# A change to a kernel

A Trainium2 kernel in Tile. Each change is traced through the code before it is run; then its result is given, and at the end why.

## The inputs

From the reference program:

~~~python
D_MODEL = 2048
BATCH = 1
SEQ = 512
DEPTH = 1
DEC_BATCH = 8
DEC_SEQ = 4
PAST_LEN = 2048
PAGE_SIZE = 128
A_HEADS = 8
A_KV_HEADS = 4
A_HEAD_DIM = 128
A_WIDTH = A_HEADS * A_HEAD_DIM
A_KV_WIDTH = A_KV_HEADS * A_HEAD_DIM
IDX_HEADS = 16
IDX_DIM = 64
TOPK_MAX = 256
Q_BLOCK = 128
ROPE_THETA = 10000.0
CHUNK = 128
B_GROUPS = 8
B_GROUP_DIM = 128
B_WIDTH = B_GROUPS * B_GROUP_DIM
N_MEM = 256
M_HEADS = 4
M_HEAD_DIM = 256
M_WIDTH = M_HEADS * M_HEAD_DIM
EPS = 1e-6
SPLIT_SIZES = (A_WIDTH, A_KV_WIDTH, A_KV_WIDTH, IDX_HEADS * IDX_DIM, IDX_DIM, IDX_HEADS, A_WIDTH,
               B_WIDTH, B_WIDTH, B_WIDTH,
               M_WIDTH, M_WIDTH,
               D_MODEL, D_MODEL, D_MODEL)
D_IN = sum(SPLIT_SIZES)
kernel_name = "hybrid_dsa_chunkmlp_memxattn_step"
_gather_rows = jax.vmap(lambda rows, idx: rows[idx])
_first_inputs = setup_inputs
_narrow_inputs = setup_inputs
~~~

The reference program's inputs, by name, type and shape:

~~~text
x_prompt: float32 [1, 512, 2048]
x_sample: float32 [8, 4, 2048]
cache_k: float32 [160, 128, 4, 128]
cache_v: float32 [160, 128, 4, 128]
cache_kidx: float32 [160, 128, 64]
cache_mem_k: float32 [8, 256, 4, 256]
cache_mem_v: float32 [8, 256, 4, 256]
page_table: int32 [8, 16]
mem_prompt: float32 [1, 256, 2048]
g_pre: float32 [2048]
w_in: float32 [2048, 15440]
g_q: float32 [128]
g_k: float32 [128]
g_mq: float32 [256]
g_mk: float32 [256]
g_mem: float32 [2048]
w_mem_kv: float32 [2048, 2048]
g_sgu: float32 [1024]
w_s: float32 [8, 128, 128]
b_s: float32 [8, 128]
w_pa: float32 [1024, 2048]
w_pb: float32 [1024, 2048]
w_pc: float32 [1024, 2048]
w_out: float32 [2048, 2048]
~~~

## The kernel

This version passes the check below. Parts that the changes do not touch are left out, as marked.

~~~python
from collections import deque
from contextlib import ExitStack
import concourse.bass as bass
import concourse.tile as tile
from concourse import mybir
from concourse._compat import with_exitstack
F32 = mybir.dt.float32
F32R = mybir.dt.float32r
BF16 = mybir.dt.bfloat16
I32 = mybir.dt.int32
U32 = mybir.dt.uint32
AF = mybir.ActivationFunctionType
OP = mybir.AluOpType
AX = mybir.AxisListType
PSUM = bass.MemoryType.PSUM
DRAM = bass.MemoryType.DRAM
D = 2048
KT = 16
TP = 512
NS = 32
T = TP + NS
TH = T // 2
EPS = 1e-6
MASKED = -2.0e38
TAKEN = -3.0e38
SA = 128.0 ** -0.5
SC = 256.0 ** -0.5
PW = 512
NRAW = 6
NW = 4
NZ = 3
NG = 5
SLACK = 0.1
R1, R2 = 16, 0
PM = 0.5
A1, A2, A3 = 2.0, 2.0, 3.0
C_AQ, C_AK, C_AV, C_AQI, C_AKI = 0, 1024, 1536, 2048, 3072
C_AG, C_BU, C_BV, C_BG, C_CQ, C_CG, C_RA, C_RB, C_RC = (
    3152, 4176, 5200, 6224, 7248, 8272, 9296, 11344, 13392)
class Engine:
    def __init__(self, flow, engine, key):
        self.flow, self.engine, self.key = flow, engine, key
    def __getattr__(self, op):
        f = getattr(self.engine, op)
        def call(*args, **kwargs):
            r = f(*args, **kwargs)
            self.flow.enter(self.key, op, args, kwargs)
            return r
        return call
class Flow:
    def __init__(self):
        self.t = dict.fromkeys(("pe", "act", "dve", "pool", "sp", "hwdge", "dma"), 0.0)
        self.ready, self.used, self.by, self.tags = {}, {}, {}, {}
        self.table, self.last = None, {}
    def tile(self, pool, shape, dt, name, tag=None, bufs=None):
        ap = pool.tile(shape, dt, name=name, tag=tag or name, bufs=bufs)
        tn = ap.tensor
        seen = self.tags.setdefault(tn.tag, [])
        n = bufs or tn.bufs or tn.tag_meta.bufs
        if len(seen) >= n:
            self.ready[tn.name] = self.used.get(seen[-n], 0.0)
        seen.append(tn.name)
        return ap
    def sooner(self, a, b, margin):
        now = self.t["pe"]
        return max(self.t[a], now) + margin <= max(self.t[b], now)
    def due(self, *aps):
        return max(self.ready.get(a.tensor.name, 0.0) for a in aps) + SLACK
    def part(self, ap, time):
        self.ready[ap.tensor.name] = time
    def enter(self, key, op, args, kwargs):
        aps = []
        for x in list(args) + list(kwargs.values()):
            if isinstance(x, bass.AP):
                aps.append(x)
            elif isinstance(x, bass.IndirectOffsetOnAxis):
                aps.append(x.ap)
        out = kwargs.get("out", args[0] if args else None)
        outs = [a for a in (out, kwargs.get("accum_out")) if isinstance(a, bass.AP)]
        ins = [a for a in aps if not any(a is o for o in outs)]
        start = self.t[key]
# ... lines 82 to 97 left out
        for a in ins:
            m = 1
            for d in a.shape[1:]:
                m *= d
            if key != "pe":
                n = max(n, m)
        if key == "pe":
            if op == "transpose":
                c = 0.109
# ... lines 107 to 110 left out
            else:
                c = max(n / 600, 0.03)
        elif "dma" in op:
            size = 4 * n * out.shape[0]
            if key == "pool":
                self.t[key] = start + 1.1
                start += 1.7
            else:
                self.t[key] = start + 0.05
                self.t["hwdge"] = max(start, self.t["hwdge"]) + 0.475
                start = self.t["hwdge"] + 0.65
            self.t["dma"] = max(start, self.t["dma"]) + size / 360e3
            end = self.t["dma"] + 1.0
            for a in aps:
                self.used[a.tensor.name] = max(self.used.get(a.tensor.name, 0.0), end)
            for a in outs:
                self.ready[a.tensor.name] = end
                self.by[a.tensor.name] = "dma"
            return
        elif key == "act":
            c = n / 1200 + (0.19 if "accum_out" in kwargs else 0.09)
            func = args[2] if op == "activation" else None
            if func in (AF.Exp, AF.Sigmoid) and func != self.table:
# ... lines 134 to 153 left out
    def log(self, *what):
        pass
    def _stall(self, side, main):
        pass
    def _awake(self, s):
        w = s[1]
        return w is None or (w() if callable(w) else w <= self.t["pe"] + 0.05)
    def _step(self, s):
        try:
            s[1] = next(s[0])
            return True
        except StopIteration:
            return False
    def run(self, main, side):
        side = [[g, None] for g in side]
        main = [main, None]
        while main or side:
# ... lines 171 to 183 left out
            if not moved:
                self._stall(side, main)
                times = [s[1] for s in side + ([main] if main else []) if not callable(s[1])]
                self.t["pe"] = max(self.t["pe"] + 0.05, min(times)) if times else self.t["pe"] + 0.5
                self.idle = getattr(self, "idle", 0) + (0 if times else 1)
                assert self.idle < 20000, "no stream can go on"
def halves(ap):
    return ap.rearrange("p (a b) -> p a b", a=2)
@with_exitstack
def decoder_step(
    ctx: ExitStack, tc: tile.TileContext,
    x_prompt, x_sample, cache_k, cache_v, cache_kidx, cache_mem_k, cache_mem_v, page_table,
    mem_prompt, g_pre, w_in, g_q, g_k, g_mq, g_mk, g_mem, w_mem_kv, g_sgu, w_s, b_s,
    w_pa, w_pb, w_pc, w_out, rope_tab,
    y_prompt, y_sample, k_prompt, v_prompt, kidx_prompt, mem_k_prompt, mem_v_prompt,
    k_sample, v_sample, kidx_sample, chunk_v_sample,
):
    nc = tc.nc
    flow = Flow()
    V, S, G, PE, SP = (Engine(flow, e, k) for e, k in (
        (nc.vector, "dve"), (nc.scalar, "act"), (nc.gpsimd, "pool"), (nc.tensor, "pe"), (nc.sync, "sp")))
    due = flow.due
    xp = x_prompt.rearrange("b s d -> (b s) d")
    xs = x_sample.rearrange("b t d -> (b t) d")
    mem = mem_prompt.rearrange("b s d -> (b s) d")
    yp = y_prompt.rearrange("b s d -> (b s) d")
    ys = y_sample.rearrange("b t d -> (b t) d")
    consts = ctx.enter_context(tc.tile_pool(name="consts", bufs=1))
    wp = ctx.enter_context(tc.tile_pool(name="wp", bufs=NW))
    big = ctx.enter_context(tc.tile_pool(name="big", bufs=2))
    small = ctx.enter_context(tc.tile_pool(name="small", bufs=4))
    zp = ctx.enter_context(tc.tile_pool(name="zp", bufs=2, space=PSUM))
    sp = ctx.enter_context(tc.tile_pool(name="sp", bufs=1, space=PSUM))
    dram = ctx.enter_context(tc.tile_pool(name="dram", bufs=1, space=DRAM))
    ctx.enter_context(tc.manual_schedule())
    def scratch(name, shape):
        return dram.tile(shape, F32, name=name)
# ... lines 221 to 242 left out
    def sm(shape, name, dt=F32, bufs=None):
        return flow.tile(small, shape, dt, name, bufs=bufs)
    def psum_tile(tag):
        return flow.tile(sp, [128, 512], F32, tag, bufs=2 if tag == "pa" else 1)
    def psum(tag):
        t = psum_tile(tag)
        yield due(t)
        return t
    def bcast(dst, src_ap, n, parts=128):
        SP.dma_start(dst, bass.AP(tensor=src_ap.tensor, offset=src_ap.offset, ap=[[0, parts], [1, n]]))
    ident = consts.tile([128, 128], F32, name="ident")
    warm = consts.tile([128, 1], F32, name="warm")
    G.memset(warm, 0.0)
    S.activation(warm, warm, AF.Identity, scale=1.0)
# ... lines 257 to 259 left out
    junks = deque(consts.tile([128, 256], BF16, name="junk_v%d" % i) for i in range(4))
    def junk(p, n):
        junks.rotate()
        return junks[0][:p, :n]
    junk_a = consts.tile([128, 128], BF16, name="junk_a")
    gT = consts.tile([128, 18], F32, name="gT")
    GMQ = 16
    def rsqrt(ss, n, p, w, name="rsq"):
        v, i, y, t = (sm([128, 8], name + x, dt, bufs=2)[:p, :w]
                      for x, dt in (("v", F32), ("i", I32), ("y", F32), ("t", F32)))
        V.tensor_scalar(v, ss, 1.0 / n, EPS, op0=OP.mult, op1=OP.add)
        V.tensor_scalar(i, v.bitcast(I32), 1, None, op0=OP.logical_shift_right)
        V.tensor_scalar(i, i, -1.0, 1597463007.0, op0=OP.mult, op1=OP.add)
        cur = i.bitcast(F32)
        for _ in range(3):
            V.tensor_mul(t, cur, cur)
            V.scalar_tensor_tensor(t, t, -0.5, v, op0=OP.mult, op1=OP.mult)
            V.scalar_tensor_tensor(y, t, 1.5, cur, op0=OP.add, op1=OP.mult)
            cur = y
        return y
    def split_from(hi, lo, src):
        S.copy(hi, src)
        V.tensor_sub(lo, src, hi)
    def mm3(out, a, b, start=True, stop=True):
        PE.matmul(out, a[0], b[0], start=start, stop=False)
        PE.matmul(out, a[0], b[1], start=False, stop=False)
        PE.matmul(out, a[1], b[0], start=False, stop=stop)
    def tr(out, in_):
        p = in_.shape[0]
        PE.transpose(out, in_, ident[:p, :p])
    class Unit:
        def __init__(self, parts, emit, done, cond=None, after=None):
            self.parts, self.emit, self.done, self.cond, self.after = parts, emit, done, cond, after
    class Weights:
        def __init__(self):
            self.parts, self.raw, self.hl, self.loaded, self.used = [], {}, {}, 0, 0
        def add(self, units):
            for u in units:
                u.first = len(self.parts)
                self.parts += u.parts
        def load(self):
            if self.loaded < len(self.parts):
                src, k, n = self.parts[self.loaded]
                raw = flow.tile(wp, [128, PW], F32, "raw", bufs=NRAW)
                SP.dma_start(raw[:, :k * n].rearrange("p (k n) -> p k n", k=k), src)
                self.raw[self.loaded] = raw[:, :k * n], k
                self.loaded += 1
        def stream(self):
            i = 0
            while i < len(self.parts):
# ... lines 310 to 314 left out
                n = raw.shape[-1]
                pool = ep if i < len(mem_units) * 16 and i % 2 else wp
                hi, lo = (flow.tile(pool, [128, PW], F32R, x, bufs=4)[:, :n] for x in ("whi", "wlo"))
                S.copy(hi, raw)
# ... lines 319 to 322 left out
    def project(units):
        for u in units:
            if u.cond:
                yield u.cond
            z = flow.tile(zp, [128, 2, 512], F32, "z")
            for h in range(len(u.parts)):
                i = u.first + h
                yield lambda: i in weights.hl
                hl = weights.hl.pop(i)
                yield due(*hl)
                yield from u.emit(z, h, hl)
                weights.used += 1
            if u.after:
                yield u.after
            r = u.done(z)
            if r is not None:
                yield from r
            yield None
    def columns(w, c0, m, kts, rhs, done, cond=None, ready=None, over=None):
        n = PW // 128
        parts = [(w[h * n * 128:(h + 1) * n * 128, c0:c0 + m].rearrange("(k p) c -> p k c", p=128), n, m)
                 for h in range(kts // n)]
        def emit(z, h, hl):
            for kk in range(n):
                kt = h * n + kk
                if ready and not ready(kt)():
                    yield ready(kt)
                xh, xl = rhs(kt)
                if ready:
                    yield due(xl)
                for wt, xt in ((0, 0), (0, 1), (1, 0)):
                    for a in range(2):
                        PE.matmul(z[:m, a, :TH], hl[wt][:, kk, :], (xh, xl)[xt][:, a * TH:(a + 1) * TH],
                                  start=(kt == 0 and wt + xt == 0), stop=(kt == kts - 1 and wt == 1))
                if over:
                    over()
                if kk % 2 == 1:
                    yield
        return Unit(parts, emit, lambda z: done(z[:, :, :TH]), cond)
    early = ExitStack()
    ep = early.enter_context(tc.tile_pool(name="early", bufs=1))
    grows = ep.tile([18, 128], F32, name="grows")
    memT = [ep.tile([128, KT, 256], F32R, name="memT%d" % i) for i in range(2)]
    hT = [flow.tile(big, [128, KT, T], F32R, "x35") for i in range(2)]
    gmk_b = ep.tile([128, 256], F32, name="gmk_b")
    gB = ep.tile([128, D], F32, name="gB")
    flags = {}
    def have(*names):
        return lambda: all(n in flags for n in names)
    def xin():
        return flow.tile(ep, [128, D], F32, "xin", bufs=2)
    def sumsq_rows(src, n, p):
        jk = flow.tile(ep, [128, D], BF16, "junk", bufs=1)
        ss = sm([128, 1], "ss")
        S.activation(jk[:p], src, AF.Square, accum_out=ss[:p])
        return ss[:p]
    def early_stream():
        rows = []
        rows = [xin(), xin()]
        arrive = {}
        for q in range(4):
            cs = slice(q * 512, (q + 1) * 512)
            for t in range(2):
                SP.dma_start(rows[t][:, cs], mem[t * 128:(t + 1) * 128, cs])
                arrive[t, q] = due(rows[t]) - SLACK
            if q == 0:
                SP.dma_start(grows[0:16], g_mem.rearrange("(k p) -> k p", p=128))
                SP.dma_start(grows[16:18], g_mq.rearrange("(k p) -> k p", p=128))
            weights.load()
            if q % 2 == 0:
                weights.load()
        bcast(gB, g_pre, D)
        bcast(gmk_b, g_mk, 256)
        tags = ("pa", "pa", "pp", "ps")
        n = 0
        for q in range(4):
            for t in range(2):
                flow.part(rows[t], arrive[t, q])
                yield due(rows[t])
                tp = yield from psum(tags[n % 3])
                n += 1
                for kk in range(4):
                    kt = q * 4 + kk
                    tr(tp[:, kk * 128:(kk + 1) * 128], rows[t][:, kt * 128:(kt + 1) * 128])
                if n == 1:
                    gps = psum_tile("ps")
                    yield due(grows)
                    tr(gps[:, :18], grows)
                    V.tensor_copy(gT, gps[:, :18])
                yield due(tp)
                for m in range(2):
                    for kk in range(4):
                        kt = q * 4 + kk
                        src = tp[:, kk * 128:(kk + 1) * 128]
                        gcol = gT[:, kt:kt + 1]
                        hi, lo = (x[:, kt, t * 128:(t + 1) * 128] for x in memT)
                        if m == 0:
                            S.activation(hi, src, AF.Identity, scale=gcol)
                        else:
                            V.scalar_tensor_tensor(lo, src, gcol, hi, op0=OP.mult, op1=OP.subtract)
            flags["mem%d" % q] = 1
        for t in range(2):
            ss = sumsq_rows(rows[t], D, 128)
            flags["memrs%d" % t] = rsqrt(ss, D, 128, 1, "mrs%d" % t)
        flags["mem"] = 1
        xrows = {}
        def fetch(t):
            if t < 5:
                p = 128 if t < 4 else NS
                xt = xin()
                SP.dma_start(xt[:p], xp[t * 128:(t + 1) * 128] if t < 4 else xs)
                xrows[t] = xt, p
        def scale(t):
            xt, p = xrows[t]
            yield due(xt)
            r = rsqrt(sumsq_rows(xt[:p], D, p), D, p, 1)
            for q in range(2):
                cs = slice(q * 1024, (q + 1) * 1024)
                V.scalar_tensor_tensor(xt[:p, cs], xt[:p, cs], r, gB[:p, cs], op0=OP.mult, op1=OP.mult)
                yield None
        fetch(0)
        fetch(1)
        yield from scale(0)
        for t in range(5):
            xt, p = xrows.pop(t)
            if t < 4:
                yield from scale(t + 1)
            for q in range(4):
                yield due(xt)
                tp = yield from psum(tags[n % 4])
                n += 1
                for kk in range(4):
                    kt = q * 4 + kk
                    tr(tp[:, kk * 128:kk * 128 + p], xt[:p, kt * 128:(kt + 1) * 128])
                yield due(tp)
                src = tp.rearrange("p (k t) -> p k t", k=4)[:, :, :p]
                split_from(hT[0][:, q * 4:q * 4 + 4, t * 128:t * 128 + p],
                           hT[1][:, q * 4:q * 4 + 4, t * 128:t * 128 + p], src)
            fetch(t + 2)
        flags["h"] = 1
    def h_rhs(kt):
        return hT[0][:, kt, :], hT[1][:, kt, :]
    mem_jobs = deque()
    def mem_stream():
        for _ in range(4):
            yield lambda: mem_jobs
            c, mos = mem_jobs.popleft()
            for t in range(2):
                mo = mos[t]
                if c < 2:
                    ss = sm([128, 2], "ss2")
                    for hh in range(2):
                        part = mo[:, hh * 256:(hh + 1) * 256]
                        V.scalar_tensor_tensor(junk(128, 256), part, 1.0, part, op0=OP.mult, op1=OP.mult,
                                               accum_out=ss[:, hh:hh + 1])
                    r = rsqrt(ss, 256, 128, 2)
                    for hh in range(2):
                        part = mo[:, hh * 256:(hh + 1) * 256]
                        V.scalar_tensor_tensor(part, part, r[:, hh:hh + 1], gmk_b, op0=OP.mult, op1=OP.mult)
                yield due(mo)
                rows = slice(t * 128, (t + 1) * 128)
                dst = (mem_k_prompt if c < 2 else mem_v_prompt).rearrange("b s h d -> (b s) (h d)")
                cc = slice((c % 2) * 512, (c % 2) * 512 + 512)
                SP.dma_start(dst[rows, cc], mo)
                SP.dma_start((mk_d if c < 2 else mv_d)[rows, cc], mo)
    def mem_unit(c):
        n = PW // 512
        parts = [(w_mem_kv[h * n * 128:(h + 1) * n * 128, c * 512:(c + 1) * 512].rearrange("(k p) c -> p k c", p=128),
                  n, 512) for h in range(KT // n)]
        def emit(z, h, hl):
            for kk in range(n):
                kt = h * n + kk
                while "mem%d" % (kt // 4) not in flags:
                    yield have("mem%d" % (kt // 4))
                for t in range(2):
                    a = [m[:, kt, t * 128:(t + 1) * 128] for m in memT]
                    mm3(z[:, t, :], a, (hl[0][:, kk, :], hl[1][:, kk, :]), start=kt == 0, stop=kt == KT - 1)
                yield
        def done(z):
            mos = []
            for t in range(2):
                mo = flow.tile(ep, [128, 512], F32, "mo", bufs=4)
                S.activation(mo, z[:, t, :], AF.Identity, scale=flags["memrs%d" % t])
                mos.append(mo)
            mem_jobs.append((c, mos))
        return Unit(parts, emit, done, after=have("mem"))
# ... lines 509 to 511 left out
    def zfree():
        return live[0] < NZ
    def keep_z(job, m=128):
        def done(z):
            zc = flow.tile(mpool["z"], [128, T], F32, "zc", bufs=NZ)
            S.copy(halves(zc[:m]), z[:m])
            live[0] += 1
            jobs.append(job(zc))
        return done
    def r_done(n, f):
        def done(z):
            sg = flow.tile(mpool["r"], [128, T], F32, "rz", bufs=1)
            S.activation(halves(sg), z, AF.Sigmoid)
            SP.dma_start(r_d[n][f * 128:(f + 1) * 128, :], sg)
        return done
    def in_unit(c0, job, m=128):
        return columns(w_in, c0, m, KT, h_rhs, keep_z(job, m), zfree)
# ... lines 529 to 532 left out
    JOB = {}
    def late(name, *a):
        return lambda zc: JOB[name](zc, *a)
    def with_r(unit, n=1):
        in_units.append(unit)
        for _ in range(n):
            if r_units:
                in_units.append(r_units.popleft())
    first = in_unit(C_AQI, late("qi", 0))
    first.cond = lambda: zfree() and "h" in flags
    in_units.append(first)
    for m in range(1, 8):
# ... lines 545 to 573 left out
    def o_rhs(n):
        return lambda k: o_parts[n, k]
    def o_ready(n):
        return lambda k: lambda: (n, k) in o_parts
    def o_over():
        freed[0] += 1
    freed = [0]
    def merge_done(n, f):
        def done(z):
            mstate["evac"](n, f, z)
        return done
# ... lines 585 to 589 left out
    out_units = [columns(w_out, f * 128, 128, KT, lambda k: (mT[0][:, k, :], mT[1][:, k, :]),
                         (lambda f: lambda z: mstate["out"](f, z))(f)) for f in range(KT)]
    weights.add(mem_units + in_units + tail_units + merge_units + out_units)
    wstream = weights.stream()
    class Until:
        def __init__(self, gen):
            self.gen, self.wait, self.over = gen, None, False
# ... lines 597 to 611 left out
    def phase_main(units, name):
        yield from project(units)
        ended[name] = 1
# ... lines 615 to 617 left out
    def pool(name):
        return side.enter_context(tc.tile_pool(name=name, bufs=1))
# ... lines 620 to 622 left out
    def TP_(name="tp", dt=F32):
        return flow.tile(tpool, [128, T], dt, name, tag="tp", bufs=4)
    def KK(name="kk", dt=F32R, n=512):
        return flow.tile(kpool, [128, T], dt, name, tag="kk", bufs=8)[:, :n]
    def PT(name="pt", dt=F32):
        return flow.tile(apool, [128, 512], dt, name, tag="pt", bufs=4)
    def PH(name="ph", dt=F32R):
        return flow.tile(apool, [128, 512], dt, name, tag="ph", bufs=4)
    def OT(name="ot"):
        return flow.tile(apool, [128, 256], F32, name, tag="ot", bufs=2)
    def TS(name="ts", dt=F32):
        return flow.tile(spool, [128, 512], dt, name, tag="ts", bufs=5)
    def RP(name="rp"):
        return flow.tile(rpool, [128, 2 * T], F32, name, tag="rp", bufs=2)
    def K1(shape, name, dt=F32):
        return flow.tile(keep, shape, dt, name)
    def v4(ap, a=4):
        return ap[:, :512].rearrange("p (a b) -> p a b", a=a)
# ... lines 641 to 651 left out
    sc = flow.tile(keep, [64, 1028], F32, "sc", bufs=1)
# ... lines 653 to 656 left out
    tab = {}
    def rope_rows(src, blk, cos, sin, p):
        sw = TP_("sw")
        for b in range(p // blk):
            o, i = b * blk, (b ^ 1) * blk
            S.copy(sw[o:o + blk], src[i:i + blk])
        V.tensor_mul(src[:p], src[:p], cos[:p])
        G.tensor_mul(sw[:p], sw[:p], sin[:p])
        yield due(sw)
        V.tensor_add(src[:p], src[:p], sw[:p])
    def sample_tr(src, n=128):
        tp = yield from psum("pp")
        tr(tp[:NS, :n], src[:n, TP:])
        yield due(tp)
        o = sm([NS, 128], "orow2", bufs=3)
        S.copy(o[:, :n], tp[:NS, :n])
        yield due(o)
        return o[:, :n]
    def prompt_tr(src, n=128):
        tp = yield from psum("pp")
        for t in range(4):
            tr(tp[:, t * n:(t + 1) * n], src[:n, t * 128:(t + 1) * 128])
        yield due(tp)
        return tp[:, :4 * n].rearrange("p (t c) -> p t c", t=4)
    def job_qi(zc, m):
        yield due(zc)
        yield from rope_rows(zc, 32, tab["cosi"], tab["sini"], 128)
        yield due(zc)
        SP.dma_start(qi_d[m * 128:(m + 1) * 128, :], zc)
        live[0] -= 1
        if m == 7:
            flags["qi"] = 1
    def job_ki(zc):
        yield due(zc)
# ... lines 691 to 703 left out
        SP.dma_start(w_d, wT[:NS, 4, :])
        flags["ki"] = 1
        tp = yield from prompt_tr(zc, 64)
        o = TP_("orow")
# ... lines 708 to 714 left out
    def rope_table(g):
        t = RP("rtab")[:, :1024].rearrange("p (k t c) -> p k t c", k=4, t=4)
        cs = TP_("cs")[:, :512].rearrange("p (i t c) -> p i t c", i=2, t=4)
        for i in range(2):
            SP.dma_start(cs[:, i], rope_tab[2 + i, :TP, :64].rearrange("(t p) c -> p t c", p=128))
        gb = sm([128, 128], "gb128", bufs=1)
        bcast(gb, g, 128)
        yield due(cs, gb)
        for k, (i, o) in enumerate(((0, 0), (1, 64), (0, 64), (1, 0))):
            V.tensor_mul(t[:, k], cs[:, i], gb[:, None, o:o + 64].to_broadcast([128, 4, 64]))
        return t
    def norm_rope(zc, tb):
        tp = yield from prompt_tr(zc)
        y = v4(TP_("y"))
        S.copy(y, tp)
        ss = sm([128, 4], "ss4", bufs=2)
        for t in range(4):
            S.activation(junk_a, y[:, t, :], AF.Square, accum_out=ss[:, t:t + 1])
        yield due(ss)
        r = rsqrt(ss, 128, 128, 4)
        for t in range(4):
            V.tensor_scalar(y[:, t, :], y[:, t, :], r[:, t:t + 1], None, op0=OP.mult)
# ... lines 737 to 746 left out
    def rows4(d):
        return d.rearrange("(t p) c -> p t c", p=128)
    def job_k(zc, g):
        if g == 0:
            tab["q"] = yield from rope_table(g_q)
            tab["k"] = yield from rope_table(g_k)
        yield due(zc)
        o2 = yield from sample_tr(zc)
        SP.dma_start(raw_d[:, 1024 + g * 128:1024 + (g + 1) * 128], o2)
        o = yield from norm_rope(zc, tab["k"])
        live[0] -= 1
        SP.dma_start(kcols[:, :, g * 128:(g + 1) * 128], o)
        SP.dma_start(rows4(k_d)[:, :, g * 128:(g + 1) * 128], o)
    def job_v(zc, g):
        yield due(zc)
        o2 = yield from sample_tr(zc)
        SP.dma_start(v_sample.rearrange("b s h d -> (b s) (h d)")[:, g * 128:(g + 1) * 128], o2)
        SP.dma_start(vs_d[:, g * 128:(g + 1) * 128], o2)
        tp = yield from prompt_tr(zc)
        live[0] -= 1
        o = v4(TP_("vrow"))
        S.copy(o, tp)
        yield due(o)
        SP.dma_start(vcols[:, :, g * 128:(g + 1) * 128], o)
        SP.dma_start(rows4(v_d)[:, :, g * 128:(g + 1) * 128], o)
    def job_q(zc, h):
        yield due(zc)
        o2 = yield from sample_tr(zc)
        SP.dma_start(raw_d[:, h * 128:(h + 1) * 128], o2)
        o = yield from norm_rope(zc, tab["q"])
        live[0] -= 1
        SP.dma_start(rows4(q_d)[:, :, h * 128:(h + 1) * 128], o)
        if h % 2:
            flags["kvq%d" % (h // 2)] = 1
    def job_cq(zc, h, dt):
        yield due(zc)
# ... lines 783 to 785 left out
        for t in range(4):
            S.activation(junk_a, tp[:, t, :], AF.Square, accum_out=ssc[dt][:, t:t + 1])
        SP.dma_start(cq_d[(2 * h + dt) * 128:(2 * h + dt + 1) * 128, :], zc[:, :TP])
        live[0] -= 1
        if dt:
            ss = sm([128, 4], "ssc", bufs=1)
            V.tensor_add(ss, ssc[0], ssc[1])
            r = rsqrt(ss, 256, 128, 4)
            V.tensor_scalar(cms[:, h, :], r, SC, None, op0=OP.mult)
            flags["cq%d" % h] = 1
    ssc = [K1([128, 4], "ssc%d" % i) for i in range(2)]
    def job_bv(zc, g):
        yield due(zc)
        gc = slice(g * 128, (g + 1) * 128)
        o2 = yield from sample_tr(zc)
        SP.dma_start(bv_d[TP:, gc], o2)
        S.activation(junk_a[:NS], o2, AF.Square, accum_out=ssq[:NS, 4, g:g + 1])
        tp = yield from prompt_tr(zc)
        live[0] -= 1
        o = v4(TP_("bvrow"))
        S.copy(o, tp)
        for t in range(4):
            S.activation(junk_a, o[:, t, :], AF.Square, accum_out=ssq[:, t, g:g + 1])
        yield due(o)
        SP.dma_start(bvd[:, :, gc], o)
        if g == 7:
            flags["bv"] = 1
    mix = {}
    def job_bu(zc, g):
        yield have("mix%d" % g)
        mix[g] = s = TP_("mix")
        SP.dma_start(s, mix_d[g * 128:(g + 1) * 128, :])
        yield due(zc, s)
        V.tensor_mul(s, zc, s)
        live[0] -= 1
    def silu_times(zc, o, dst):
        sg = TP_("sg")
        S.activation(sg, zc, AF.Sigmoid)
        V.tensor_mul(o, o, zc)
        yield due(sg)
        V.tensor_mul(o, o, sg)
        live[0] -= 1
        yield due(o)
        SP.dma_start(dst, o)
    def job_bg(zc, g):
        yield due(zc)
        yield from silu_times(zc, mix.pop(g), gb_d[g * 128:(g + 1) * 128, :])
    def job_gate(zc, f, o_d, g_d, *ready):
        yield have(*ready)
        o = TP_("ol")
        rows = slice(f * 128, (f + 1) * 128)
        SP.dma_start(o, o_d[rows, :])
        yield due(zc, o)
        yield from silu_times(zc, o, g_d[rows, :])
    JOB.update(qi=job_qi, ki=job_ki, k=job_k, v=job_v, q=job_q, cq=job_cq, bv=job_bv, bu=job_bu, bg=job_bg,
               gate=job_gate)
    def post_stream():
        t = RP("itab")
        for i, n in enumerate(("cosi", "sini")):
            tab[n] = t[:, i * T:(i + 1) * T]
            SP.dma_start(tab[n], rope_tab_i[i])
        while True:
            yield lambda: jobs or "in" in ended
            if not jobs:
                return
            yield from jobs.popleft()
    rope_tab_i = rope_tab.rearrange("a t c -> a (t c)")[:2].rearrange("a (p t) -> a p t", p=128)
    def page_rows():
# ... lines 854 to 860 left out
        V.tensor_scalar(pio, pio, 7, None, op0=OP.bitwise_and)
        piof = sm([128, 1], "piof", bufs=1)
        V.tensor_scalar(piof, pio, 4.0, None, op0=OP.mult)
        ptf = sm([128, 8], "ptf", bufs=1)
        V.tensor_scalar(ptf, ptb, 32.0, piof, op0=OP.mult, op1=OP.add)
        idx = sm([128, 4, 8], "kgi", U32, 1)
        for c in range(4):
            V.tensor_scalar(idx[:, c, :], ptf, float(c), None, op0=OP.add)
        yield due(idx)
        return idx
    def sample_index():
# ... lines 872 to 874 left out
        got = {}
        def fetch(n):
            if n < len(order):
                c, pr = order[n]
                kg = TS("kg")
                for e in range(2):
                    G.indirect_dma_start(out=kg[:, e * 256:(e + 1) * 256], out_offset=None, in_=kidx_rows,
                                         in_offset=bass.IndirectOffsetOnAxis(
                                             ap=idx[:, c, 2 * pr + e:2 * pr + e + 1], axis=0))
                got[n] = kg
        wz = sm([128, 4, NS], "wz", bufs=1)
# ... lines 886 to 896 left out
        for n in range(4):
            fetch(n)
        yield have("qi", "ki")
        qs0 = PT("qs0").rearrange("p (j t) -> p j t", j=16)
# ... lines 901 to 906 left out
        for hf in range(2):
            ph = slice(hf * 64, hf * 64 + 64)
            for bq in range(2):
                qz = v4(PT("qz"))
# ... lines 911 to 922 left out
        def weigh(acc, dots, n, pr):
            rh, rl = PH("rh")[:, :n], PH("rl")[:, :n]
            S.activation(rh, dots, AF.Relu)
            V.scalar_tensor_tensor(rl, dots, 0.0, rh, op0=OP.max, op1=OP.subtract)
            yield due(rl)
            mm3(acc, (wzh[:, pr, :], wzl[:, pr, :]), (rh, rl), start=pr == 0, stop=pr == 3)
        for n, (c, pr) in enumerate(order):
# ... lines 930 to 936 left out
            yield due(tp)
            fetch(n + 4)
            kh, kl = PH("kh"), PH("kl")
            split_from(kh, kl, tp)
            yield due(kl)
            dots = yield from psum("pa")
            for hf in range(2):
                for e in range(2):
                    es = slice(e * 256, (e + 1) * 256)
                    mm3(dots[:, hf * 256:(hf + 1) * 256], qss[hf, 2 * pr + e], (kh[:, es], kl[:, es]),
                        start=e == 0, stop=e == 1)
# ... lines 948 to 964 left out
        V.memset(sc[:32, 1024:], TAKEN)
        V.tensor_reduce(sc[32:, 1024:], nb.rearrange("q (b t) -> q t b", b=8), axis=AX.X, op=OP.max)
        flags["sidx"] = 1
    def prompt_index():
        G.memset(selb[0], 0.0)
# ... lines 970 to 972 left out
        got = {}
        def fetch(n):
            if n < len(order):
                blk, j0 = order[n]
                qd = v4(PT("qd"))
                for e in range(2):
                    SP.dma_start(qd[e * 64:(e + 1) * 64], qsv[:, j0:j0 + 4, blk * 128:(blk + 1) * 128])
                got[n] = qd
        fetch(0)
        for n, (blk, j0) in enumerate(order):
            nk = (blk + 1) * 128
# ... lines 984 to 988 left out
            V.tensor_sub(qsp[64:], qd[64:], qsp[64:])
            fetch(n + 1)
            yield due(qsp)
            def dots(jj):
                s = yield from psum("pa")
                PE.matmul(s[:, :nk], qsp[:, jj, :], kih[:, :nk], start=True, stop=False)
                PE.matmul(s[:, :nk], qsp[:, jj, :], kil[:, :nk], start=False, stop=True)
                return s
            nxt = yield from dots(0)
            for jj in range(4):
# ... lines 999 to 1007 left out
                else:
                    V.scalar_tensor_tensor(acc, r[:, :nk], wT[:, blk, j:j + 1], acc, op0=OP.mult, op1=OP.add)
            if j0 == 12:
                G.affine_select(out=acc[:, blk * 128:], in_=acc[:, blk * 128:], pattern=[[-1, 128]],
                                compare_op=OP.is_ge, fill=MASKED, base=0, channel_multiplier=1)
                flags["pidx%d" % blk] = 1
    def idle(ahead):
        return lambda: flow.t["dve"] <= flow.t["pe"] + ahead
    def prompt_choice():
        for blk in range(1, 4):
            yield have("pidx%d" % blk)
            acc = selb[blk]
            yield due(acc)
            for r in range(16):
                m8 = sm([128, 8], "m8", bufs=2)
                V.max(out=m8, in_=acc)
                V.match_replace(out=acc, in_to_replace=m8, in_values=acc, imm_value=TAKEN)
                yield idle(A2)
            V.tensor_scalar(acc, acc, -2.5e38, -1e30, op0=OP.is_gt, op1=OP.mult)
            flags["sel%d" % blk] = 1
    def sample_stream():
        yield from sample_choice()
        yield from sample_work()
    def softmax_rows(p_ap, mx, scale):
        nm = sm([128, 1], "nm")
        if isinstance(scale, float):
            V.tensor_scalar(nm, mx, -scale, None, op0=OP.mult)
        else:
            V.tensor_scalar(nm, mx, scale, -1.0, op0=OP.mult, op1=OP.mult)
        s_ = sm([128, 1], "sm")
        S.activation(p_ap, p_ap, AF.Exp, bias=nm, scale=scale, accum_out=s_)
        ri = sm([128, 1], "ri")
        V.reciprocal(ri, s_)
        V.tensor_scalar(p_ap, p_ap, ri, None, op0=OP.mult)
    def attend(g):
# ... lines 1043 to 1062 left out
        for blk in range(4):
            nk = (blk + 1) * 128
            cols = slice(blk * 128, (blk + 1) * 128)
            ss = []
            for r in range(2):
                s = yield from psum("pa")
                mm3(s[:, :nk], [x[:, cols] for x in qq[r]], [x[:, :nk] for x in kk])
                ss.append(s)
            pts = []
            for r in range(2):
                yield due(ss[r])
                pt = PT()
                mx = sm([128, 1], "mx")
                V.tensor_tensor_reduce(pt[:, :nk], ss[r][:, :nk], selb[blk], 1.0, TAKEN, OP.add, OP.max, mx)
                softmax_rows(pt[:, :nk], mx, SA)
                pts.append(pt)
# ... lines 1079 to 1101 left out
            SP.dma_start(oa_d.rearrange("(h d) t -> d h t", d=128)[:, 2 * g:2 * g + 2, cols],
                         ot.rearrange("p (r q) -> p r q", r=2))
        flags["att%d" % g] = 1
    def mem_attend(h):
        raws = []
# ... lines 1107 to 1135 left out
        for b2 in range(2):
# ... lines 1137 to 1145 left out
            mx = sm([128, 2], "mx2", bufs=2)
            V.tensor_reduce(mx, pt.rearrange("p (b m) -> p b m", b=2), axis=AX.X, op=OP.max)
            for bb in range(2):
                softmax_rows(pt[:, bb * 256:(bb + 1) * 256], mx[:, bb:bb + 1],
# ... lines 1150 to 1171 left out
            for dt in range(2):
                SP.dma_start(oc_d[(2 * h + dt) * 128:(2 * h + dt + 1) * 128, b2 * 256:(b2 + 1) * 256], ots[dt])
        flags["matt%d" % h] = 1
    def mixing():
        gs_b, bs_b = (RP(n)[:, :1024].rearrange("p (g c) -> p g c", g=8) for n in ("gs_b", "bs_b"))
        bcast(gs_b.rearrange("p g c -> p (g c)"), g_sgu, 1024)
        bcast(bs_b.rearrange("p g c -> p (g c)"), b_s, 1024)
        vrs = sm([128, 8], "vrs", bufs=1)
        yield have("bv")
        yield due(ssq)
        for p, t0, t1 in ((128, 0, 4), (NS, 4, 5)):
            ss = sm([128, 4], "ssb", bufs=1)
            V.tensor_reduce(ss[:p, :t1 - t0], ssq[:p, t0:t1, :], axis=AX.X, op=OP.add)
            V.tensor_copy(vrs[:p, t0:t1], rsqrt(ss[:p, :t1 - t0], 1024, p, t1 - t0))
        cvs = chunk_v_sample.rearrange("b t g d -> (b t) (g d)")
        spread = sm([4, 8, 4], "spread", bufs=1)
# ... lines 1188 to 1194 left out
        got = {}
        def fetch(g):
            if g < 8:
                gc = slice(g * 128, (g + 1) * 128)
                vr, v2, wt = v4(PT("vr")), sm([NS, 128], "v2", bufs=2), PT("wt")[:, :128]
                SP.dma_start(vr, bvd[:, :, gc])
                SP.dma_start(v2, bv_d[TP:, gc])
                SP.dma_start(wt, w_s[g])
                got[g] = vr, v2, wt
        fetch(0)
        for g in range(8):
            gc = slice(g * 128, (g + 1) * 128)
            vr, v2, wt = got.pop(g)
            yield due(vr, v2, wt, gs_b, bs_b)
            G.affine_select(out=wt, in_=wt, pattern=[[-1, 128]], compare_op=OP.is_ge, fill=0.0,
                            base=0, channel_multiplier=1)
            fetch(g + 1)
            for t in range(4):
                V.scalar_tensor_tensor(vr[:, t, :], vr[:, t, :], vrs[:, t:t + 1], gs_b[:, g, :],
# ... lines 1214 to 1247 left out
            SP.dma_start(mix_d[gc, :], out)
            flags["mix%d" % g] = 1
        flags["mixed"] = 1
    def att_stream():
        yield from sample_index()
        yield from prompt_index()
        yield have("kvq3")
        yield from mixing()
        for g in range(4):
            yield from attend(g)
        for h in range(4):
            yield from mem_attend(h)
    def sample_choice():
# ... lines 1261 to 1274 left out
        V.tensor_copy(row, best[32:, ::-1])
        V.tensor_scalar(off, sidx[32:, ::-1], 1024.0, None, op0=OP.add)
        V.tensor_copy(key, sidx[:NS])
        V.tensor_tensor(eq, best[:NS], row, op=OP.is_ge)
# ... lines 1279 to 1288 left out
        SP.dma_start(ptq, bass.AP(tensor=page_table.tensor, offset=page_table.offset, ap=[[16, 8], [0, 4], [1, 16]]))
# ... lines 1290 to 1292 left out
        for p in range(16):
# ... lines 1294 to 1296 left out
            yield idle(2.0)
        V.scalar_tensor_tensor(row, row, 128.0, off, op0=OP.mult, op1=OP.add)
        V.tensor_scalar(eq, pgf, 16.0, -1e30, op0=OP.is_equal, op1=OP.mult)
        for dst, rw in ((gidx, row), (smask, eq)):
# ... lines 1301 to 1305 left out
            V.tensor_copy(dst, tp[:, :2 * NS].rearrange("p (h i) -> p h i", h=2))
        add = sm([NS, 4], "add4", bufs=1)
        for t in range(4):
            V.scalar_tensor_tensor(junk(NS, 256), key, float(2048 + t), key, op0=OP.is_equal, op1=OP.mult,
                                   accum_out=add[:, t:t + 1])
        V.tensor_scalar(add, add, 1.0, -1e30, op0=OP.is_lt, op1=OP.mult)
        nm = sm([NS, NS], "nm32", bufs=1)
        V.tensor_copy(nm.rearrange("p (b t) -> p b t", b=8), add[:, None, :].to_broadcast([NS, 8, 4]))
        G.affine_select(out=nm, in_=nm, pattern=[[-4, 8], [0, 4]], compare_op=OP.is_ge, fill=-1e30,
                        base=0, channel_multiplier=1)
# ... lines 1316 to 1319 left out
        for gq in range(2):
            src = nm_d[gq * 16:(gq + 1) * 16, :]
            SP.dma_start(nmask[:, gq, :], bass.AP(tensor=src.tensor, offset=src.offset, ap=[[NS, 16], [0, 8], [1, NS]]))
    def cache_rows(cache):
        return cache.rearrange("n s h d -> (n s) (h d)")
    def fours(n):
        if n % 2:
            return [TS("v4") for c in range(4)]
        return [t[:, e * 512:(e + 1) * 512] for t in (RP("v4"), RP("v4")) for e in range(2)]
    def sample_norm(src_d, heads, hd, g, dsts, rope, then=None):
        gb = TS("gbs")[:NS, :hd]
        bcast(gb, g, hd, NS)
        per = 512 // hd
        for c in range(0, heads, per):
# ... lines 1334 to 1336 left out
            yield due(x, gb)
            ss = sm([NS, 4], "sns", bufs=1)[:, :per]
            for h in range(per):
                V.scalar_tensor_tensor(junk(NS, hd), xv[:, h, :], 1.0, xv[:, h, :], op0=OP.mult, op1=OP.mult,
                                       accum_out=ss[:, h:h + 1])
            r = rsqrt(ss, hd, NS, per)
            for h in range(per):
                V.scalar_tensor_tensor(xv[:, h, :], xv[:, h, :], r[:, h:h + 1], gb, op0=OP.mult, op1=OP.mult)
            o = x
            if rope:
# ... lines 1347 to 1349 left out
                ct, st = (rope[:, i, None, :].to_broadcast([NS, 4, 64]) for i in range(2))
                for a, b, op in ((0, 64, OP.subtract), (64, 0, OP.add)):
                    V.tensor_mul(ov[:, :, a:a + 64], xv[:, :, a:a + 64], ct)
                    V.tensor_mul(u, xv[:, :, b:b + 64], st)
# ... lines 1354 to 1364 left out
    hold = {}
    def sample_softmax(src, groups, scale, dst, new=None, new_dst=None):
        for gq in range(groups):
            yield due(src)
            tp = yield from psum("ps")
            for h in range(2):
                tr(tp[:, h * 128:(h + 1) * 128], src[:, h, gq * 128:(gq + 1) * 128])
            yield due(tp)
            pt = TS("spt")[:, :288 if new is not None else 256]
# ... lines 1374 to 1376 left out
            mx = sm([128, 1], "mx")
            V.tensor_reduce(mx, pt, axis=AX.X, op=OP.max)
            softmax_rows(pt, mx, scale)
            yield due(pt)
# ... lines 1381 to 1391 left out
    def out_features(o, pick):
        oc = TS("oc")
        S.copy(oc, o)
        yield due(oc)
        tp = yield from psum("ps")
        for k in range(4):
            tr(tp[:, k * 128:(k + 1) * 128], oc[:, k * 128:(k + 1) * 128])
        yield due(tp)
        for k in range(4):
            d, s = pick(k, tp[:, k * 128:(k + 1) * 128])
            V.tensor_copy(d, s)
    def sample_work():
        yield have("kvq3")
        cs = sm([NS, 2, 64], "css", bufs=1)
        for i in range(2):
            SP.dma_start(cs[:, i], rope_tab[2 + i, TP:, :64])
        yield due(cs)
        qz = flow.tile(spool, [128, 1024], F32, "qbc", bufs=2).rearrange("p (g i h) -> p g i h", g=4, h=8)
        G.memset(qz, 0.0)
        yield from sample_norm(raw_d[:, 1024:], 4, 128, g_k, (k_sample.rearrange("b s h d -> (b s) (h d)"),), cs,
                               lambda h: kTs[:, h, :])
        yield from sample_norm(raw_d, 8, 128, g_q, (qs_d,), cs, lambda h: qz[:, h // 2, :, h])
        yield due(kTs, qz, nmask)
        tp = yield from psum("ps")
# ... lines 1416 to 1421 left out
        hd = flow.tile(keep, [128, 2048], F32, "hold", tag="sc", bufs=1)
# ... lines 1423 to 1429 left out
        def dots(k_ap, q_ap, dst, heads, width):
            for h in range(heads):
                V.scalar_tensor_tensor(junk(128, width), k_ap(h), 1.0, q_ap(h), op0=OP.mult, op1=OP.mult,
                                       accum_out=dst(h))
        kgat = {}
        def kfetch(n):
            if n < 2 * NS:
                kgat[n] = TS("kgat")
                G.indirect_dma_start(out=kgat[n], out_offset=None, in_=cache_rows(cache_k),
                                     in_offset=bass.IndirectOffsetOnAxis(ap=gidx[:, n % 2, n // 2:n // 2 + 1], axis=0))
        qbs = {}
        def fetch_qb(i):
            if i < NS:
                qb = flow.tile(spool, [128, 1024], F32, "qbc", bufs=2)
                bcast(qb, qs_d[i:i + 1, :], 1024)
                qbs[i] = qb
        for n in range(NG):
# ... lines 1447 to 1459 left out
        def vfetch(n):
            if n < 16:
                vfour[n] = fours(n)
                for c in range(4):
                    G.indirect_dma_start(out=vfour[n][c], out_offset=None, in_=cache_rows(cache_v),
                                         in_offset=bass.IndirectOffsetOnAxis(
                                             ap=gidx[:, n % 2, n // 2 * 4 + c:n // 2 * 4 + c + 1], axis=0))
        yield have("mixed")
        vfetch(0)
        pz = [flow.tile(spool, [128, 1024], F32, "qbc", bufs=2).rearrange("p (h i c) -> p h i c", h=2, i=16)
# ... lines 1470 to 1500 left out
        SP.dma_start(oa_d.rearrange("(h d) t -> d h t", d=128)[:, :, TP:], hold["oaS"])
        flags["oa"] = 1
        yield have("cq3")
        yield from sample_norm(cqr_d, 4, 256, g_mq, (cqs_d,), None)
        got = {}
        mitems = [(b, x) for b in range(8) for x in range(2)]
        def fetch_m(n):
            if n < len(mitems):
                b, x = mitems[n]
                ks = []
                for mt in range(2):
                    k_ = TS("kc")
                    SP.dma_start(k_.rearrange("p (h d) -> p h d", h=2),
                                 cache_mem_k[b, mt * 128:(mt + 1) * 128, 2 * x:2 * x + 2, :])
                    ks.append(k_)
                got[n] = ks
        fetch_m(0)
        qn = [(b, x, t) for b, x in mitems for t in range(0, 4, 2)]
        def fetch_q(n):
            if n < len(qn):
                b, x, t = qn[n]
                qb = flow.tile(spool, [128, 1024], F32, "qbc", bufs=2)
                for e in range(2):
                    bcast(qb[:, e * 512:(e + 1) * 512], cqs_d[b * 4 + t + e:b * 4 + t + e + 1, x * 512:(x + 1) * 512], 512)
                got["q", n] = qb
# ... lines 1526 to 1544 left out
        def mvfetch(n):
            if n < 8:
                vfour[n] = fours(n)
                bq, hh, mt = n // 4, n // 2 % 2, n % 2
                for c in range(4):
                    SP.dma_start(vfour[n][c].rearrange("p (h d) -> p h d", h=2),
                                 cache_mem_v[bq * 4 + c, mt * 128:(mt + 1) * 128, 2 * hh:2 * hh + 2, :])
# ... lines 1552 to 1573 left out
    mg = ctx.enter_context(tc.tile_pool(name="mg", bufs=1))
    mpool["r"] = mg
    macc = mg.tile([128, KT, T], F32, name="macc")
    mT += [flow.tile(big, [128, KT, T], F32R, "x35") for i in range(2)]
    NO = 10
    def MG(name):
        return flow.tile(mg, [128, 640], F32, name, tag="mgt", bufs=4)
    rg = {}
    rlist = [(n, f) for n in "bca" for f in range(KT)]
    def fetch_r(k):
        if k < len(rlist):
            n, f = rlist[k]
            sg = MG("rg")[:, :T]
            SP.dma_start(sg, r_d[n][f * 128:(f + 1) * 128, :])
            rg[n, f] = sg
    xr = {}
    def fetch_x(f):
        if f < KT:
            x = MG("xr").rearrange("p (t c) -> p t c", t=5)
            cc = slice(f * 128, (f + 1) * 128)
            SP.dma_start(x[:, :4, :], xp.rearrange("(t p) c -> p t c", p=128)[:, :, cc])
            SP.dma_start(x[:NS, 4, :], xs[:, cc])
            xr[f] = x
# ... lines 1597 to 1612 left out
    def out(f, z):
        yt = MG("yt")[:, :T]
        S.copy(halves(yt), z)
        outq.append((f, yt))
    mstate.update(evac=evac, out=out)
    def o_stream():
        order = [(n, g_d, k) for n, g_d in (("b", gb_d), ("c", gc_d), ("a", ga_d)) for k in range(8)]
        raws = {}
        def load(i):
            if i < len(order):
                raws[i] = raw = flow.tile(mg, [128, T], F32, "oraw", bufs=2)
                SP.dma_start(raw, order[i][1][order[i][2] * 128:(order[i][2] + 1) * 128, :])
        load(0)
        load(1)
        for i, (n, _, k) in enumerate(order):
            yield lambda: i < freed[0] + NO
            yield due(raws[i])
            hl = [flow.tile(mg, [128, T], F32R, x, bufs=NO) for x in ("oh", "ol")]
# ... lines 1631 to 1658 left out
_INS = ['x_prompt', 'x_sample', 'cache_k', 'cache_v', 'cache_kidx', 'cache_mem_k', 'cache_mem_v', 'page_table',
        'mem_prompt', 'g_pre', 'w_in', 'g_q', 'g_k', 'g_mq', 'g_mk', 'g_mem', 'w_mem_kv', 'g_sgu', 'w_s', 'b_s',
        'w_pa', 'w_pb', 'w_pc', 'w_out']
_OUTS = [((1, 512, 2048), 'float32'), ((8, 4, 2048), 'float32'), ((1, 512, 4, 128), 'float32'),
# ... lines 1663 to 1665 left out
def _rope_tables():
    import numpy as np
    pos = np.concatenate([np.arange(512), np.tile(2048 + np.arange(4), 8)]).astype(np.float32)
    out = np.zeros((4, 544, 128), np.float32)
    for i, half in ((0, 32), (2, 64)):
# ... lines 1671 to 1673 left out
        if i == 0:
            out[0] = np.tile(np.concatenate([c.T, c.T]), (2, 1)).reshape(544, 128)
            out[1] = np.tile(np.concatenate([-s.T, s.T]), (2, 1)).reshape(544, 128)
# ... lines 1677 to 1679 left out
def kernel(**inputs):
# ... lines 1681 to 1687 left out
    for name in _INS + ['rope_tab']:
        a = _rope_tables() if name == 'rope_tab' else _np.ascontiguousarray(inputs[name])
        arrays[f"in_{name}_dram"] = a
        args.append(nc.dram_tensor(f"in_{name}_dram", a.shape, _mybir.dt.from_np(a.dtype), kind="ExternalInput").ap())
    for i, (shape, dtype) in enumerate(_OUTS):
        dt = _mybir.dt.from_np(_np.dtype(dtype))
        args.append(nc.dram_tensor(f"out_{i}_dram", shape, dt, kind="ExternalOutput").ap())
# ... lines 1695 to 1699 left out
~~~

## The check

Each version is built for the chip and then run in the instruction-level simulator with its race detector on. The run must end, and the outputs must be finite and agree with the reference within bounds. A version can fail by a data race, a semaphore race, a deadlock, NaN or inf, wrong values, a read of memory that it has not written, or a refusal by the build. The simulator fills memory that was never written with NaN and refuses most reads of bytes that still belong to an earlier tile. Tile gives a tile its slot at its first write; tiles of one tag take their slots in the order in which the code first writes them, while other ready work may be reordered; a deadlock over slots is found when the kernel is built. The race detector takes semaphore waits and drains, with what follows from them, as order. Queue order serves between TensorE's matmuls and transposes, except in the row-tile case below; on another engine it does not order a compute instruction's write after an earlier compute instruction's read, whatever the distance. It also counts as data races, when nothing orders them, two engines on one PSUM bank and 32-partition quadrant, reads included; two matmuls from different row tiles of one tiling mode into one bank and quadrant; and two Pool instructions in which different Q7 cores both read or both write the same 16 partitions, the cores being counted from each operand's start partition. A wait on an engine's compute instruction covers its earlier compute instructions. Most reads of SBUF or PSUM bytes last written under another tensor's name are refused, padding included.

## Change 1, to the kernel above

~~~diff
--- before.py
+++ after.py
@@ -30,6 +30,7 @@
 NW = 4
 NZ = 3
 NG = 5
+CA, CD = 0.5, 1.5
 SLACK = 0.1
 R1, R2 = 16, 0
 PM = 0.5
@@ -371,11 +372,17 @@
         return lambda: all(n in flags for n in names)
     def xin():
         return flow.tile(ep, [128, D], F32, "xin", bufs=2)
-    def sumsq_rows(src, n, p):
-        jk = flow.tile(ep, [128, D], BF16, "junk", bufs=1)
-        ss = sm([128, 1], "ss")
-        S.activation(jk[:p], src, AF.Square, accum_out=ss[:p])
-        return ss[:p]
+    def calm(engine, ahead):
+        return lambda: flow.t[engine] <= flow.t["pe"] + ahead
+    def row_scale(src, p, name="rsq"):
+        ss = sm([128, 4], "ss")
+        for q in range(4):
+            yield calm("act", CA)
+            jk = flow.tile(ep, [128, 512], BF16, "junk", bufs=2)
+            S.activation(jk[:p], src[:, q * 512:(q + 1) * 512], AF.Square, accum_out=ss[:p, q:q + 1])
+        yield due(ss)
+        V.tensor_reduce(ss[:p, :1], ss[:p], axis=AX.X, op=OP.add)
+        return rsqrt(ss[:p, :1], D, p, 1, name)
     def early_stream():
         rows = []
         rows = [xin(), xin()]
@@ -391,8 +398,6 @@
             weights.load()
             if q % 2 == 0:
                 weights.load()
-        bcast(gB, g_pre, D)
-        bcast(gmk_b, g_mk, 256)
         tags = ("pa", "pa", "pp", "ps")
         n = 0
         for q in range(4):
@@ -421,27 +426,32 @@
                         else:
                             V.scalar_tensor_tensor(lo, src, gcol, hi, op0=OP.mult, op1=OP.subtract)
             flags["mem%d" % q] = 1
+        bcast(gmk_b, g_mk, 256)
         for t in range(2):
-            ss = sumsq_rows(rows[t], D, 128)
-            flags["memrs%d" % t] = rsqrt(ss, D, 128, 1, "mrs%d" % t)
+            flags["memrs%d" % t] = yield from row_scale(rows[t], 128, "mrs%d" % t)
         flags["mem"] = 1
         xrows = {}
         def fetch(t):
             if t < 5:
                 p = 128 if t < 4 else NS
                 xt = xin()
-                SP.dma_start(xt[:p], xp[t * 128:(t + 1) * 128] if t < 4 else xs)
+                for q in range(4):
+                    yield calm("dma", CD)
+                    cs = slice(q * 512, (q + 1) * 512)
+                    SP.dma_start(xt[:p, cs], xp[t * 128:(t + 1) * 128, cs] if t < 4 else xs[:, cs])
+                    if t == 0:
+                        bcast(gB[:, cs], g_pre[cs], 512)
                 xrows[t] = xt, p
         def scale(t):
             xt, p = xrows[t]
-            yield due(xt)
-            r = rsqrt(sumsq_rows(xt[:p], D, p), D, p, 1)
+            yield due(xt, gB)
+            r = yield from row_scale(xt[:p], p)
             for q in range(2):
                 cs = slice(q * 1024, (q + 1) * 1024)
                 V.scalar_tensor_tensor(xt[:p, cs], xt[:p, cs], r, gB[:p, cs], op0=OP.mult, op1=OP.mult)
                 yield None
-        fetch(0)
-        fetch(1)
+        yield from fetch(0)
+        yield from fetch(1)
         yield from scale(0)
         for t in range(5):
             xt, p = xrows.pop(t)
@@ -458,7 +468,7 @@
                 src = tp.rearrange("p (k t) -> p k t", k=4)[:, :, :p]
                 split_from(hT[0][:, q * 4:q * 4 + 4, t * 128:t * 128 + p],
                            hT[1][:, q * 4:q * 4 + 4, t * 128:t * 128 + p], src)
-            fetch(t + 2)
+            yield from fetch(t + 2)
         flags["h"] = 1
     def h_rhs(kt):
         return hT[0][:, kt, :], hT[1][:, kt, :]
~~~

### Trace

1. The diff, in order:
- Constants `CA, CD = 0.5, 1.5` are added.
- `sumsq_rows` becomes the generator `row_scale`. Tag `junk` goes from one [128, 2048] BF16 slot to two [128, 512] slots. Tag `ss` goes from [128,1] to [128,4]. One Square becomes four, followed by an in-place `V.tensor_reduce` and `rsqrt`.
- `calm` is a new wait condition on the Python time model.
- `bcast(gB…)` and `bcast(gmk_b…)` leave the start. `gmk_b` is filled after the four mem quarters, and `gB` in quarters inside `fetch(0)`.
- `fetch` becomes a generator with four column DMAs per tile of tag `xin`. `scale` also waits on `gB`. All callers use `yield from`.

2. Shapes in `row_scale`, first use: `rows[0]` is [128, 2048]. q=0 reads columns 0:512 and q=3 reads 1536:2048. `jk[:p]` is [128,512] and equals the input. `accum_out=ss[:p, q:q+1]` is [128,1]. After q=3 all four columns of rows 0..p-1 are written. For the last tile p = NS = 32, so `ss[:32]` is written in full and only `ss[:32]` is reduced. No unwritten byte is read.

3. Does a Square add to an earlier accumulator value? Each column gets its own instruction, as `ssc[dt][:, t:t + 1]` does in `job_cq`, where four separate columns serve as four separate sums. The total of four 512-column sums is the old 2048-column sum, up to fp32 rounding. `rsqrt` still divides by `D`, since `1.0 / n` gets n = D.

4. `V.tensor_reduce(ss[:p, :1], ss[:p], axis=AX.X, op=OP.add)` writes element 0, which it also reads. Could the write come before the reads? The result of an add over X exists only after all four elements are consumed. The Trainium skill's vector engine page gives `tensor_reduce` only the 1× program, so the two-port hazard of overlapping operands does not apply. It is one instruction on one engine, all fp32 in SBUF. The form [p,1] from [p,n] matches `V.tensor_reduce(mx, pt, axis=AX.X, op=OP.max)`. Closed.

5. The reduce runs on Vector after writes by Scalar. `yield due(ss)` is only an estimate; the real wait comes from Tile's tracking of the `ss` tile. The same tracking covers the next reader, `V.tensor_scalar(v, ss, …)` in `rsqrt`, which takes [p,1] against w = 1.

6. Slots of `junk`: the four Squares of one call use slots 0,1,0,1. Each `jk` has one accessor, its own write, so the third is released by the first, an earlier instruction. Size per partition is 2 × 1024 = 2048 bytes against 4096 before. `ss` is [128,4] with 4 slots, where 16 bytes replace 4 before padding, and only this stream's printed code uses the tag. There are seven calls in all (two mem, five x), strictly one after another, each tile finished with before the next call. No slot cycle.

7. Can tag `rsqy` (bufs=2) now deadlock? `scale` holds `r` over one `yield None`. In that window `mem_stream` may also call `rsqrt`. Such a call's result takes the other slot and is last read before `yield due(mo)`, so a second call finds that slot free again and does not need `r`'s. Between two `rsqrt` calls `mem_stream` always passes a yield (`yield due(mo)`), so one step holds at most one call. That `yield None` window is the old one: the new yields in `row_scale` all come before `rsqrt`, and `rsqrt` itself has none. The round loop of `run` is partly left out; the window itself does not widen. The mem results use the separate tags `mrs0y` and `mrs1y`, one tile each.

8. `xin` (bufs=2): the third tile, `fetch(0)`, needs `rows[0]` released. Its readers are the transposes and the four Squares of `row_scale(rows[0])`, all emitted before `fetch(0)` starts. `fetch(1)` takes the slot of `rows[1]`, whose last Square is likewise emitted. In the loop, t=0: `scale(1)`, transposes of tile 0, then `fetch(2)` into tile 0's slot. t=2: `fetch(4)` with p=32 and `xs[:, cs]` [32,512] into `xt[:32, cs]`. t=3 and t=4 call `fetch(5)` and `fetch(6)`, which do nothing. `xrows[t]` is set at the end of each fetch, before `scale(t)` or `pop(t)`. Every slot wait looks back to earlier code.

9. Is any `fetch` called without iteration, leaving its body unrun? The three calls `fetch(0)`, `fetch(1)` and `fetch(t + 2)` all have `yield from`. The other functions of that name are local to their own generators. `row_scale` is always under `yield from`, so `r` and `flags["memrs%d"]` hold APs.

10. `gB`: q=0..3 at t == 0 write columns 0:512 up to 1536:2048, sourced from `g_pre[cs]`. `bcast` uses that slice's tensor and offset, 0, 512, 1024, 1536, with [[0,128],[1,512]]. The first reader is `gB[:p, cs]` in `scale(0)`, emitted after `fetch(0)` has ended. All 2048 columns are written under its own name, and Tile holds Vector for the DMAs.

11. `gmk_b`: read in `mem_stream` after `mem_jobs` has an entry. That entry is made in `done`, which `project` calls after `yield u.after` with `have("mem")`. `flags["mem"] = 1` follows `bcast(gmk_b, g_mk, 256)`, so the write is first in code order.

12. Can `calm` never turn true? `_awake` evaluates callables. When nothing moves, `run` raises `pe` to the nearest time or by 0.5, so a fixed `act` or `dma` time is overtaken. While other streams move, DMA work is bounded: raw tiles depend on weights being used, and the first input unit requires `"h"`. The mem units need `"mem"`, which waits on `act` only, and main blocked there stops adding work. The 20000 idle bound is far off, at 20 fetch and 28 Square waits. `phase` is left out in part, but side generators with callable waits already exist, such as `mem_stream`.

13. PSUM: tags `pa`, `pp`, `ps` and the order of transposes and evacuations are unchanged, and no new instruction touches PSUM. The new operands are SBUF on Scalar and Vector and DRAM to SBUF on SP, which are legal.

14. Weighing: no fault was found. The riskiest new access is the Vector read of `gB`, now filled in quarters; it is closed by `yield from fetch(0)` standing before `yield from scale(0)`. Next is the in-place reduce, closed by its result depending on all four inputs. What remains is scheduler code out of view meeting the new interleaving. The forecast is a pass.

Verdict before the run: it passes the check (chance of passing: 92 in 100).

### Result

The version passed the check.

## Why change 1 passed

A near version read memory that it had not written, or went out of bounds:

~~~text
RuntimeError: Attempt to read data for sbuf tensor gmk_b_123 (id: 19) accessed memory that's uninitialized
~~~

From that version to this one:

~~~diff
--- before.py
+++ after.py
@@ -427,4 +427,5 @@
                             V.scalar_tensor_tensor(lo, src, gcol, hi, op0=OP.mult, op1=OP.subtract)
             flags["mem%d" % q] = 1
+        bcast(gmk_b, g_mk, 256)
         for t in range(2):
             flags["memrs%d" % t] = yield from row_scale(rows[t], 128, "mrs%d" % t)
@@ -451,6 +452,4 @@
                 yield None
         yield from fetch(0)
-        yield calm("dma", CD)
-        bcast(gmk_b, g_mk, 256)
         yield from fetch(1)
         yield from scale(0)
~~~

Program order is the order in which the generators emit, and Tile can make a read wait only for a write already emitted. The easiest place to break was `gmk_b`, whose fill moved from the start of `early_stream` to a point after the mem quarters. Its printed reader is in `mem_stream`: `V.scalar_tensor_tensor(part, part, r[:, hh:hh + 1], gmk_b, ...)`. It runs only once `mem_jobs` holds an entry, which `done` in `mem_unit` appends, and `project` holds `done` behind `after=have("mem")`. Here `bcast(gmk_b, g_mk, 256)` stands before `flags["mem"] = 1`, so the fill always comes first.

The near version put the fill after `yield from fetch(0)` and another `yield calm("dma", CD)`. The flag was already up, and those yields let `project` and `mem_stream` emit the read before any fill. Its message names `gmk_b_123` as uninitialized. It does not name the reading instruction; `mem_stream`'s read is the likely one.

`gB` was also moved, but its reader `scale(0)` is in the same generator after `yield from fetch(0)`, so all four quarters are emitted first. The deciding rule comes from the code and the message: emit the write before raising the flag that admits the reader.

On a chip. No chip run of this version is shown, and a pass in the simulator leaves that open.

The trace in hindsight. Step 11 decided it: it traced `gmk_b` through `mem_jobs`, `u.after` and `have("mem")`, and found the fill ahead of the flag. The near run confirms that this order carries the result. Step 14 ranked `gB` as riskiest instead, though its writer and reader share one generator.

One side remark is false. Step 12 says `"mem"` "waits on `act` only"; `row_scale` also has the timed wait `yield due(ss)`, so `act` is only the `calm` condition there. Its counts hold: 5 × 4 = 20 fetch waits and 7 × 4 = 28 Square waits.

Steps 7 and 12 lean on `run`, partly left out. The pass settles their deadlock and idle-bound doubts for this build.

To carry over. When a fill is moved later in a kernel emitted by interleaved generators, find the flag that admits each reader in another generator and check that the fill is emitted before that flag is raised, with every yield between them counted as a chance for the reader to go first.
